# Hybrid transformer block: sparse, gated linear and cross attention, then feed-forward

A Trainium2 kernel in Tile, and a series of changes to it. Each change is traced through the code, then its result is given.

The kernel keeps most activations transposed, with features on partitions and 512 tokens on the free axis, and streams the large weight blocks through the `w`, `wh` and `wl` tiles as a high and a low float32r part. `mm3` multiplies three of the four part products into a PSUM bank, and `project` and `natural` run it over the contraction tiles. The stages follow one another: memory keys and values, four gated linear heads, compressed keys and values, eight sparse-attention heads, the output projection, cross-attention and the feed-forward loop. PE does matmuls and transposes, ScalarE the activations and high parts, VectorE the remaining arithmetic, and DMA moves weights, spills and outputs. Every SBUF and PSUM buffer is a tagged slot that a tile receives at its first write and gives up after its last read, and the semaphores derived from those reads and writes order the engines.

## The inputs

The reference program's inputs, by name, type and shape:

~~~text
x: float32 [1, 512, 2048]
mem: float32 [1, 256, 2048]
g_mix: float32 [1, 2048]
w_in: float32 [1, 2048, 5672]
b_nsa_gate: float32 [1, 24]
g_q: float32 [1, 128]
g_kc: float32 [1, 128]
g_ks: float32 [1, 128]
g_kw: float32 [1, 128]
pe_k: float32 [1, 32, 128]
pe_v: float32 [1, 32, 128]
w_ck1: float32 [1, 4096, 256]
w_ck2: float32 [1, 256, 128]
w_cv1: float32 [1, 4096, 256]
w_cv2: float32 [1, 256, 128]
g_nsa_out: float32 [1, 128]
w_gk2: float32 [1, 16, 512]
b_gk: float32 [1, 512]
g_gla_out: float32 [1, 256]
w_out: float32 [1, 2048, 2048]
g_cross: float32 [1, 2048]
g_mem: float32 [1, 2048]
w_cq: float32 [1, 2048, 512]
w_ck: float32 [1, 2048, 512]
w_cv: float32 [1, 2048, 512]
g_cq: float32 [1, 128]
g_ck: float32 [1, 128]
w_co: float32 [1, 512, 2048]
g_ffn: float32 [1, 2048]
w_gu: float32 [1, 2048, 11264]
w_down: float32 [1, 5632, 2048]
~~~

## The kernel

This version passes the check below.

~~~python
import math
from contextlib import ExitStack
import numpy as np
import concourse.bass as bass
import concourse.tile as tile
from concourse import mybir
from concourse._compat import with_exitstack
F32 = mybir.dt.float32
F32R = mybir.dt.float32r
U32 = mybir.dt.uint32
AF = mybir.ActivationFunctionType
OP = mybir.AluOpType
AX = mybir.AxisListType
T = 512
D = 2048
KT = D // 128
MEM = 256
NT = T // 128
D_FF = 5632
NF = D_FF // 128
FCH = 11
FT = NF // FCH
NH = 8
GH = 4
GATE_NORM = 16.0
EPS = 1e-6
HEAD_SCALE = 128.0 ** -0.5
LEVELS = (64, 32, 16, 8, 4, 2, 1)
POFF = (0, 128, 384, 768)
PTB = 1
TOFF = (0, 512, 896, 1152)
SV = {}
_n = 0
for _name, _w in (("g_mix", 16), ("g_cross", 16), ("g_mem", 16), ("g_ffn", 16), ("g_q", 1), ("g_kc", 1),
                  ("g_ks", 1), ("g_kw", 1), ("g_nsa", 1), ("g_gla", 2), ("b_gk", 4), ("g_cq", 1), ("g_ck", 1),
                  ("b_gate", 1), ("pe_k", 32), ("pe_v", 32), ("eps", 1), ("one", 1), ("valid", 4)):
    SV[_name] = (_n, _n + _w)
    _n += _w
NSV = _n
@with_exitstack
def hybrid_block(ctx: ExitStack, tc: tile.TileContext, x_t, mem_t, sv, cmat, mreset, umask, w_a, w_gate, w_b,
                 w_gk2, w_c1, w_c2, w_out, w_cq, w_ck, w_cv, w_co, w_gu, w_down, y_t):
    nc = tc.nc
    V, S, G, PE = nc.vector, nc.scalar, nc.gpsimd, nc.tensor
    pool = ctx.enter_context(tc.tile_pool(name="sb", bufs=1))
    dram = ctx.enter_context(tc.tile_pool(name="dram", bufs=12, space=bass.MemoryType.DRAM))
    psp = ctx.enter_context(tc.tile_pool(name="ps", bufs=1, space=bass.MemoryType.PSUM))
    def sb(shape, tag, bufs, dt=F32):
        return pool.tile(shape, dt, name=tag, tag=tag, bufs=bufs)
    def bank(tag="at"):
        return psp.tile([128, 512], F32, name=tag, tag=tag, bufs={"mm": 4, "at": 3, "o": 1}[tag])
    BUFS = {"X": 32, "U": 21, "Q": 4, "e": 2, "q1": 2, "sq": 3, "sh": 1, "sl": 1, "rs": 2, "nb": 1, "ss": 1}
    def row(tag, dt=F32):
        return sb([128, 512], tag, BUFS[tag], dt)
    mm = PE.matmul
    def split(hi, lo, src, gain=None):
        if gain is None:
            S.copy(hi, src)
            V.tensor_sub(lo, src, hi)
        else:
            S.activation(hi, src, AF.Copy, scale=gain)
            V.scalar_tensor_tensor(lo, src, gain, hi, op0=OP.mult, op1=OP.subtract)
    def split_row(src, gain=None, tag="X"):
        pair = row(tag, F32R), row(tag, F32R)
        split(*pair, src, gain)
        return pair
    class Weights:
        def __init__(self, src, cols):
            self.parts = []
            with tc.high_priority(offset=400):
                for a in range(0, cols, 1024):
                    b = min(a + 1024, cols)
                    raw = sb([128, 1024], "w", 3)
                    nc.sync.dma_start(raw[:, :b - a], src[:, a:b])
                    hi, lo = sb([128, 1024], "wh", 3, F32R), sb([128, 1024], "wl", 3, F32R)
                    split(hi[:, :b - a], lo[:, :b - a], raw[:, :b - a])
                    self.parts.append((hi, lo))
        def __call__(self, a, n):
            hi, lo = self.parts[a // 1024]
            c = a % 1024
            return hi[:, c:c + n], lo[:, c:c + n]
    def mm3(ps, lhs, rhs, start, stop):
        mm(ps, lhs[0], rhs[0], start=start, stop=False)
        mm(ps, lhs[0], rhs[1], start=False, stop=False)
        mm(ps, lhs[1], rhs[0], start=False, stop=stop)
    def part(pair, a, n):
        return pair[0][:, a:a + n], pair[1][:, a:a + n]
    vecs = pool.tile([128, NSV], F32, name="vecs")
    cm = pool.tile([128, 768], F32, name="cm")
    um = [row("U").bitcast(U32) for _ in range(2)]
    gk2 = row("U")[:16]
    reset = row("U")
    S.dma_start(vecs, sv)
    S.dma_start(cm, cmat)
    for i in range(2):
        S.dma_start(um[i], umask[:, 512 * i:512 * i + 512])
    S.dma_start(reset, mreset)
    S.dma_start(gk2, w_gk2)
    S.preload_act_table_set("natural_log_exp_and_others")
    ident = cm[:, 0:128]
    ones_r = pool.tile([128, 128], F32R, name="ones_r")
    dist, cdist = cm[:, 128:640], cm[:, 640:768]
    def vec(name, i=0, p=slice(0, 128)):
        a = SV[name][0] + i
        return vecs[p, a:a + 1]
    eps, one = vec("eps"), vec("one")
    S.activation(ones_r, ident, AF.Copy, bias=1.0, scale=0.0)
    gains = pool.tile([128, 2], F32, name="gains")
    V.tensor_scalar(gains[:, 0:1], vec("g_q"), -HEAD_SCALE, None, op0=OP.mult)
    V.tensor_scalar(gains[:, 1:2], vec("g_cq"), HEAD_SCALE, None, op0=OP.mult)
    g_q, g_cq = gains[:, 0:1], gains[:, 1:2]
    def inv_rms(dst, src, n, tmp):
        S.activation(dst, src, AF.Ln, bias=eps, scale=1.0 / n)
        S.activation(dst, dst, AF.Exp, scale=-0.5)
        S.activation(tmp, dst, AF.Square)
        V.scalar_tensor_tensor(tmp, src, n * EPS, tmp, op0=OP.add, op1=OP.mult)
        V.tensor_scalar(tmp, tmp, -0.5 / n, 1.5, op0=OP.mult, op1=OP.add)
        V.tensor_mul(dst, dst, tmp)
    def column_sums(sq, cols=T):
        hi, lo = row("sh", F32R)[:, :cols], row("sl", F32R)[:, :cols]
        split(hi, lo, sq)
        ps = bank()[:, :cols]
        mm(ps, ones_r, hi, start=True, stop=False)
        mm(ps, ones_r, lo, start=False, stop=True)
        return ps
    def token_norm(ss, n, cols=T):
        rs = row("rs")[:, :cols]
        inv_rms(rs, column_sums(ss, cols), n, row("sq")[:, :cols])
        return rs
    def token_norm_col(ss, n, tiles):
        ps = bank()
        for i in range(tiles):
            mm(ps[:, i:i + 1], ss[:, 128 * i:128 * i + 128], one, start=True, stop=True)
        rc = sb([128, 4], "rc", 2)[:, :tiles]
        inv_rms(rc, ps[:, :tiles], n, sb([128, 4], "rt", 1)[:, :tiles])
        return rc
    def head_norm(ps, rs, gain, dst, cols=T):
        q1 = row("q1")[:, :cols]
        V.tensor_mul(q1, ps, rs)
        sq = row("sq")[:, :cols]
        S.activation(sq, q1, AF.Square)
        pn = column_sums(sq, cols)
        r, t = row("sq")[:, :cols], row("sq")[:, :cols]
        inv_rms(r, pn, 128, t)
        if isinstance(dst, tuple):
            V.scalar_tensor_tensor(t, q1, gain, r, op0=OP.mult, op1=OP.mult)
            split(*dst, t)
        else:
            V.scalar_tensor_tensor(dst, q1, gain, r, op0=OP.mult, op1=OP.mult)
    def project(w, src, cols=T, m=128):
        ps = bank("mm")
        for kt in range(len(src)):
            mm3(ps[:m, :cols], w(m * kt, m), src[kt], start=kt == 0, stop=kt == len(src) - 1)
        return ps[:m, :cols]
    def natural(src, lhs, cols, dsts, scale):
        acc = [bank("mm") for _ in dsts]
        for kq in range(4):
            w = Weights(src[kq], 4 * cols)
            for k in range(4):
                kt = 4 * kq + k
                for i in range(len(dsts)):
                    mm3(acc[i][:, :cols], lhs(kt, i), w(cols * k, cols), start=kt == 0, stop=kt == KT - 1)
        for i, d in enumerate(dsts):
            r = scale() if i == 0 else r
            if isinstance(d, tuple):
                split(*d, acc[i][:, :cols], r[:, i:i + 1])
            else:
                S.activation(d, acc[i][:, :cols], AF.Copy, scale=r[:, i:i + 1])
    mg = []
    ssm = row("ss")
    for kq in range(4):
        t = sb([128, 1024], "w", 3)
        nc.sync.dma_start(t, mem_t[:, 1024 * kq:1024 * kq + 1024])
        for k2 in range(2):
            pair = row("X", F32R), row("X", F32R)
            for k in range(2):
                kt = 4 * kq + 2 * k2 + k
                p = part(pair, MEM * k, MEM)
                split(*p, t[:, MEM * (2 * k2 + k):MEM * (2 * k2 + k) + MEM], vec("g_mem", kt))
                mg.append(p)
            a = t[:, 512 * k2:512 * k2 + 512]
            if kq + k2 == 0:
                S.activation(ssm, a, AF.Square)
            else:
                sq = row("sq")
                S.activation(sq, a, AF.Square)
                V.tensor_add(ssm, ssm, sq)
    sm_ = ssm[:, :MEM]
    def mem_scale():
        V.tensor_add(sm_, sm_, ssm[:, MEM:])
        return token_norm_col(sm_, D, 2)
    cv = [row("U") for _ in range(2)]
    natural(w_cv, lambda kt, i: part(mg[kt], 128 * i, 128), 512, cv, mem_scale)
    rsm = token_norm(sm_, D, MEM)
    ck = [row("U") for _ in range(2)]
    for h in range(4):
        ps = project(Weights(w_ck[h], 2048), mg, MEM)
        head_norm(ps, rsm, vec("g_ck"), ck[h // 2][:, MEM * (h % 2):MEM * (h % 2) + MEM], MEM)
    memkv = []
    for t in ck + cv:
        d = dram.tile([128, 512], F32, name="memkv")
        nc.sync.dma_start(d, t)
        memkv.append(d)
    xg = []
    ss = row("ss")
    vl = []
    acc = [bank("mm") for _ in range(NT)]
    for kt in range(KT):
        if kt % 4 == 0:
            w = Weights(w_b[0, kt // 4], 2048)
        xr = row("U")
        nc.sync.dma_start(xr, x_t[:, kt, :])
        xt = split_row(xr, vec("g_mix", kt))
        xg.append(xt)
        if kt == 0:
            S.activation(ss, xr, AF.Square)
        else:
            sq = row("sq")
            S.activation(sq, xr, AF.Square)
            V.tensor_add(ss, ss, sq)
        for i in range(NT):
            mm3(acc[i], part(xt, 128 * i, 128), w(512 * (kt % 4), 512), start=kt == 0, stop=kt == KT - 1)
    rs = token_norm(ss, D)
    rc = token_norm_col(ss, D, NT)
    vl.append([row("U") for _ in range(NT)])
    for i in range(NT):
        V.tensor_scalar(vl[0][i], acc[i], rc[:, i:i + 1], None, op0=OP.mult)
    def x_lhs(kt, i):
        return part(xg[kt], 128 * i, 128)
    def in_tile(n):
        return project(Weights(w_a[n], 2048), xg)
    ga = row("U")
    gates = pool.tile([128, NT, 24], F32, name="gates")
    ps = project(Weights(w_gate, 56 * KT), xg, m=56)
    V.tensor_mul(ga[:56], ps, rs[:56])
    sg = row("q1")
    V.tensor_scalar(sg[32:56], ga[32:56], vec("b_gate", p=slice(32, 56)), None, op0=OP.add)
    S.activation(sg[32:56], sg[32:56], AF.Exp, scale=-1.0)
    V.tensor_scalar(sg[32:56], sg[32:56], 1.0, None, op0=OP.add)
    V.reciprocal(sg[32:56], sg[32:56])
    pg = bank()
    for i in range(NT):
        PE.transpose(pg[:, 24 * i:24 * i + 24], sg[32:56, 128 * i:128 * i + 128], ident[32:56, 32:56])
    V.tensor_copy(gates, pg[:, :24 * NT].rearrange("p (i h) -> p i h", h=24))
    gcmp = gates.rearrange("p i (h b) -> p i h b", b=3)[:, :, :, 0]
    va = SV["valid"][0]
    V.tensor_mul(gcmp, gcmp, vecs[:, va:va + NT][:, :, None].to_broadcast([128, NT, NH]))
    mix = [None] * KT
    def gla_prepare(h):
        q, k = row("Q"), row("Q")
        ps = in_tile(2 * h)
        V.scalar_tensor_tensor(q, ps, HEAD_SCALE, rs, op0=OP.mult, op1=OP.mult)
        ps = in_tile(2 * h + 1)
        V.tensor_mul(k, ps, rs)
        return q, k
    def gla_head(h, q, k):
        c, u = row("U"), row("U")
        pz = bank()
        mm(pz, gk2[:, 128 * h:128 * h + 128], ga[:16], start=True, stop=True)
        b = vec("b_gk", h)
        t1 = row("sq")
        S.activation(t1, pz, AF.Abs, bias=b)
        S.activation(t1, t1, AF.Exp, scale=-1.0)
        S.activation(t1, t1, AF.Ln, bias=one)
        la = row("q1")
        V.tensor_scalar(la, pz, b, 0.0, op0=OP.add, op1=OP.min)
        V.tensor_sub(la, la, t1)
        V.tensor_tensor_scan(c, reset, la, 0.0, op0=OP.mult, op1=OP.add)
        e64 = sb([128, 8], "e64", 2)
        e128 = sb([128, 4], "e128", 2)
        c8 = c.rearrange("p (n s) -> p n s", s=64)
        V.tensor_copy(e64, c8[:, :, 63])
        V.tensor_sub(u.rearrange("p (n s) -> p n s", s=64), e64[:, :, None].to_broadcast([128, 8, 64]), c8)
        at = sb([128, 1280], "P", 2)
        G.memset(at[:, :512], 0.0)
        diag = at[:, :512].rearrange("p (j i) -> p j i", i=128)
        def place(n, ps):
            m = um[n // 4][:, 128 * (n % 4):128 * (n % 4) + 128][:, None, :].to_broadcast([128, NT, 128])
            V.copy_predicated(diag, m, ps.rearrange("p (j i) -> p j i", i=128))
        ps = bank()
        for j in range(NT):
            b = slice(128 * j, 128 * j + 128)
            mm(ps[:, b], k[:, b], q[:, b], start=True, stop=True)
        place(7, ps)
        def level(s, ex):
            def v(t):
                return t.rearrange("p (n t s) -> p n t s", t=2, s=s)
            V.tensor_mul(v(ex)[:, :, 0], v(k)[:, :, 0], v(ex)[:, :, 0])
            V.tensor_mul(v(ex)[:, :, 1], v(q)[:, :, 1], v(ex)[:, :, 1])
            return ex
        for n, s in enumerate(LEVELS):
            ex = row("e")
            e4 = ex.rearrange("p (n t s) -> p n t s", t=2, s=s)
            if s == 64:
                src = [u.rearrange("p (n t s) -> p n t s", t=2, s=s), c.rearrange("p (n t s) -> p n t s", t=2, s=s)]
                sign = 1.0
            else:
                c3 = c.rearrange("p (n s) -> p n s", s=2 * s)
                V.tensor_sub(ex.rearrange("p (n s) -> p n s", s=2 * s), c3,
                             c3[:, :, s - 1:s].to_broadcast([128, T // (2 * s), 2 * s]))
                src = [e4, e4]
                sign = -1.0
            S.activation(e4[:, :, 0], src[0][:, :, 0], AF.Exp, scale=sign / GATE_NORM)
            S.activation(e4[:, :, 1], src[1][:, :, 1], AF.Exp, scale=1.0 / GATE_NORM)
            qk = level(s, ex)
            ps = bank()
            for j in range(NT):
                b = slice(128 * j, 128 * j + 128)
                mm(ps[:, b], qk[:, b], qk[:, b], start=True, stop=True)
            place(n, ps)
        for s, e in ((128, e64), (256, e128)):
            half = s // 2
            ev = e.rearrange("p (n t) -> p n t", t=2)
            cv_ = c.rearrange("p (n t s) -> p n t s", t=2, s=half)[:, :, 1]
            uv_ = u.rearrange("p (n t s) -> p n t s", t=2, s=half)[:, :, 0]
            shp = [128, T // s, half]
            V.tensor_add(cv_, cv_, ev[:, :, 0:1].to_broadcast(shp))
            V.tensor_add(uv_, uv_, ev[:, :, 1:2].to_broadcast(shp))
            if s == 128:
                V.tensor_add(e128, ev[:, :, 0], ev[:, :, 1])
            ex = row("e")
            e4 = ex.rearrange("p (n t s) -> p n t s", t=2, s=s)
            S.activation(e4[:, :, 0], u.rearrange("p (n t s) -> p n t s", t=2, s=s)[:, :, 0], AF.Exp,
                         scale=1.0 / GATE_NORM)
            S.activation(e4[:, :, 1], c.rearrange("p (n t s) -> p n t s", t=2, s=s)[:, :, 1], AF.Exp,
                         scale=1.0 / GATE_NORM)
            qk = level(s, ex)
            ps = bank()
            if s == 128:
                mm(ps[:, 0:128], qk[:, 0:128], qk[:, 128:256], start=True, stop=True)
                mm(ps[:, 128:256], qk[:, 256:384], qk[:, 384:512], start=True, stop=True)
                V.tensor_copy(at[:, 512:640], ps[:, 0:128])
                V.tensor_copy(at[:, 1152:1280], ps[:, 128:256])
            else:
                mm(ps[:, 0:256], qk[:, 0:128], qk[:, 256:512], start=True, stop=True)
                mm(ps[:, 256:512], qk[:, 128:256], qk[:, 256:512], start=True, stop=True)
                V.tensor_copy(at[:, 640:1152], ps)
        return at
    def gla_out(h, at):
        off = (512, 896, 1152)
        os = []
        pn = None
        for m in range(2):
            o = bank("at" if m else "o")
            col = 256 * (h % 2) + 128 * m
            for j in range(NT):
                v = vl[h // 2][j][:, col:col + 128]
                mm(o[:, 128 * j:128 * j + 128], v, at[:, 128 * j:128 * j + 128], start=j == 0, stop=j in (0, 3))
                if j < 3:
                    n = 128 * (3 - j)
                    mm(o[:, 128 * j + 128:512], v, at[:, off[j]:off[j] + n], start=j == 0, stop=False)
            os.append(o)
        sq, s1 = row("sq"), row("sq")
        S.activation(sq, os[0], AF.Square)
        S.activation(s1, os[1], AF.Square)
        V.tensor_add(sq, sq, s1)
        pn = column_sums(sq)
        r = row("sq")
        inv_rms(r, pn, 256, row("sq"))
        for m in range(2):
            t = row("U")
            V.scalar_tensor_tensor(t, os[m], vec("g_gla", m), r, op0=OP.mult, op1=OP.mult)
            d = dram.tile([128, 512], F32, name="gla")
            nc.sync.dma_start(d, t)
            mix[8 + 2 * h + m] = d
    for h in range(GH):
        q, k = gla_prepare(h)
        if h == 2:
            vl.append([row("U") for _ in range(NT)])
            natural(w_b[1], x_lhs, 512, vl[1], lambda: rc)
        at = gla_head(h, q, k)
        gla_out(h, at)
    def compress(which, us, pe):
        acc = bank()
        for lu in range(4):
            w = Weights(w_c1[which, lu], 2048)
            blk = row("U").rearrange("p (l n) -> p l n", n=64)
            G.memset(blk, 0.0)
            a = SV[pe][0] + 8 * lu
            p8 = vecs[:, a:a + 8][:, :, None].to_broadcast([128, 8, 31])
            for kv in range(2):
                src = us[kv].rearrange("p (n l) -> p l n", l=16)
                l0 = 8 * (lu % 2)
                n0 = lu // 2
                V.tensor_add(blk[:, :, 32 * kv:32 * kv + 31], src[:, l0:l0 + 8, n0:n0 + 31], p8)
            pair = split_row(blk.rearrange("p l n -> p (l n)"), tag="U")
            for l in range(8):
                mm3(acc[:64, :256], part(pair, 64 * l, 64), w(256 * l, 256),
                    start=lu == 0 and l == 0, stop=lu == 3 and l == 7)
        pre = acc[:64, :256]
        h1 = row("nb")[:64, :256]
        S.activation(h1, pre, AF.Exp, scale=-1.0)
        V.tensor_scalar(h1, h1, 1.0, None, op0=OP.add)
        V.reciprocal(h1, h1)
        V.tensor_mul(h1, pre, h1)
        pt = bank()
        for m in range(2):
            PE.transpose(pt[:, 64 * m:64 * m + 64], h1[:, 128 * m:128 * m + 128], ident[:64, :64])
        ht = sb([128, 2, 64], "ht", 1)
        V.tensor_copy(ht, pt[:, :128].rearrange("p (m n) -> p m n", n=64))
        return ht
    def short_rows(n):
        us = []
        for kv in range(2):
            ps = in_tile(n + kv)
            u = row("U")
            V.tensor_mul(u, ps, rs)
            us.append(u)
        return us
    c2 = row("U").rearrange("p (a m d) -> p a m d", a=2, m=2)
    nc.sync.dma_start(c2, w_c2)
    kc = pool.tile([128, 64], F32R, name="kch"), pool.tile([128, 64], F32R, name="kcl")
    ht = compress(0, short_rows(8), "pe_k")
    pk = bank()
    for m in range(2):
        mm(pk[:, :64], c2[:, 0, m, :], ht[:, m, :], start=m == 0, stop=m == 1)
    sk = sb([128, 64], "sk", 1)
    S.activation(sk, pk[:, :64], AF.Square)
    pn = column_sums(sk, 64)
    rk = sb([128, 64], "rk", 1)
    inv_rms(rk, pn[:, :64], 128, sk)
    V.scalar_tensor_tensor(sk, pk[:, :64], vec("g_kc"), rk, op0=OP.mult, op1=OP.mult)
    split(*kc, sk)
    vc = pool.tile([32, 256], F32R, name="vch"), pool.tile([32, 256], F32R, name="vcl")
    ht = compress(1, short_rows(10), "pe_v")
    pv = bank()
    for kv in range(2):
        for m in range(2):
            mm(pv[:32, 128 * kv:128 * kv + 128], ht[:, m, 32 * kv:32 * kv + 32], c2[:, 1, m, :],
               start=m == 0, stop=m == 1)
    split(*vc, pv[:32, :256])
    keys = [[None, None], [None, None]]
    for b in range(2):
        for kv in range(2):
            ps = in_tile(12 + 2 * b + kv)
            keys[b][kv] = row("U", F32R), row("U", F32R)
            head_norm(ps, rs, vec(("g_ks", "g_kw")[b]), keys[b][kv])
    vsw = [(row("U", F32R), row("U", F32R)) for _ in range(NT)]
    natural(w_b[2], x_lhs, 512, vsw, lambda: rc)
    def nsa_head(h):
        kv = h // 4
        slope = 2.0 ** -(h + 1)
        qn = row("Q", F32R), row("Q", F32R)
        head_norm(in_tile(16 + h), rs, g_q, qn)
        nb = row("nb")
        V.tensor_scalar(nb, dist, slope, None, op0=OP.mult)
        sm = sb([128, 3, NT], "sm", 2)
        mn = sb([128, 3, NT], "mn", 2)
        psc = bank()
        for i in range(NT):
            mm3(psc[:, 32 * i:32 * i + 32], part(qn, 128 * i, 128), part(kc, 32 * kv, 32), start=True, stop=True)
        pc = sb([128, NT, 32], "pc", 2)
        V.scalar_tensor_tensor(pc.rearrange("p i n -> p (i n)"), cdist, slope, psc[:, :128], op0=OP.mult, op1=OP.add)
        V.tensor_reduce(mn[:, 0, :], pc, axis=AX.X, op=OP.min)
        V.tensor_sub(pc, mn[:, 0, :][:, :, None].to_broadcast([128, NT, 32]), pc)
        S.activation(pc, pc, AF.Exp)
        V.reduce_sum(sm[:, 0, :], pc, axis=AX.X)
        ps_ = []
        for b in range(2):
            p = sb([128, 1280], "P", 2)
            for i in range(NT):
                n = 128 * (i + 1)
                s = bank()
                mm3(s[:, :n], part(qn, 128 * i, 128), part(keys[b][kv], 0, n), start=True, stop=True)
                pi = p[:, POFF[i]:POFF[i] + n]
                V.tensor_tensor_reduce(pi, s[:, :n], nb[:, 512 - n:], scale=1.0, scalar=3e38, op0=OP.add,
                                       op1=OP.min, accum_out=mn[:, 1 + b, i:i + 1])
                S.activation(pi, pi, AF.Exp, bias=mn[:, 1 + b, i:i + 1], scale=-1.0,
                             accum_out=sm[:, 1 + b, i:i + 1])
            ps_.append(p)
        cf = sb([128, 3, NT], "cf", 2)
        V.reciprocal(cf, sm)
        V.tensor_mul(cf, cf, gates[:, :, 3 * h:3 * h + 3].rearrange("p i b -> p b i"))
        V.tensor_mul(pc, pc, cf[:, 0, :][:, :, None].to_broadcast([128, NT, 32]))
        pct = bank()
        for i in range(NT):
            PE.transpose(pct[:32, 128 * i:128 * i + 128], pc[:, i, :], ident)
        pcs = row("e", F32R)[:32], row("e", F32R)[:32]
        split(*pcs, pct[:32])
        o = bank("o")
        mm3(o, part(vc, 128 * kv, 128), pcs, start=True, stop=False)
        for b in range(2):
            for i in range(NT):
                n = 128 * (i + 1)
                pi = ps_[b][:, POFF[i]:POFF[i] + n]
                V.tensor_scalar(pi, pi, cf[:, 1 + b, i:i + 1], None, op0=OP.mult)
            pt = sb([128, 1280], "PH", PTB, F32R), sb([128, 1280], "PL", PTB, F32R)
            for j in range(NT):
                n = 128 * (NT - j)
                tp = bank()
                for i in range(j, NT):
                    PE.transpose(tp[:, 128 * (i - j):128 * (i - j) + 128],
                                 ps_[b][:, POFF[i] + 128 * j:POFF[i] + 128 * j + 128], ident)
                split(*part(pt, TOFF[j], n), tp[:, :n])
                mm3(o[:, 128 * j:], part(vsw[j], 256 * b + 128 * kv, 128), part(pt, TOFF[j], n),
                    start=False, stop=b == 1 and j == NT - 1)
        sq = row("sq")
        S.activation(sq, o, AF.Square)
        pn = column_sums(sq)
        r = row("sq")
        inv_rms(r, pn, 128, row("sq"))
        mix[h] = row("U")
        V.scalar_tensor_tensor(mix[h], o, vec("g_nsa"), r, op0=OP.mult, op1=OP.mult)
    for h in range(NH):
        nsa_head(h)
    for m in range(8):
        ps = in_tile(24 + m)
        r1, e = row("q1"), row("e")
        V.tensor_mul(r1, ps, rs)
        S.activation(e, r1, AF.Exp, scale=-1.0)
        V.tensor_scalar(e, e, 1.0, None, op0=OP.add)
        V.reciprocal(e, e)
        V.tensor_mul(r1, r1, e)
        t = row("U")
        nc.sync.dma_start(t, mix[8 + m])
        V.tensor_mul(t, t, r1)
        mix[8 + m] = t
    def residual(m, ps, xr, ss):
        V.tensor_add(xr, ps, xr)
        if m == 0:
            S.activation(ss, xr, AF.Square)
        else:
            sq = row("sq")
            S.activation(sq, xr, AF.Square)
            V.tensor_add(ss, ss, sq)
    mixp = [split_row(t) for t in mix]
    xs = []
    for m in range(KT):
        t = row("U")
        nc.sync.dma_start(t, x_t[:, m, :])
        xs.append(t)
    ss = row("ss")
    x1g = []
    for m in range(KT):
        ps = project(Weights(w_out[m], 2048), mixp)
        residual(m, ps, xs[m], ss)
        x1g.append(split_row(xs[m], vec("g_cross", m)))
    rs = token_norm(ss, D)
    ckt, cv = [row("U") for _ in range(2)], [row("U") for _ in range(2)]
    for t, d in zip(ckt + cv, memkv):
        nc.sync.dma_start(t, d)
    ck = [ckt[h // 2][:, MEM * (h % 2):MEM * (h % 2) + MEM] for h in range(4)]
    cq = []
    for h in range(4):
        ps = project(Weights(w_cq[h], 2048), x1g)
        t = row("Q")
        head_norm(ps, rs, g_cq, t)
        cq.append(t)
    oc = []
    for h in range(4):
        sm = sb([128, 3, NT], "sm", 2)
        mn = sb([128, 3, NT], "mn", 2)
        halves = []
        for a in range(2):
            s = bank()
            for i in range(2):
                mm(s[:, MEM * i:MEM * i + MEM], cq[h][:, 128 * (2 * a + i):128 * (2 * a + i) + 128], ck[h],
                   start=True, stop=True)
            p = row("e")
            V.tensor_reduce(mn[:, 0, 2 * a:2 * a + 2], s.rearrange("p (i n) -> p i n", i=2), axis=AX.X, op=OP.max,
                            negate=True)
            for i in range(2):
                j = 2 * a + i
                S.activation(p[:, MEM * i:MEM * i + MEM], s[:, MEM * i:MEM * i + MEM], AF.Exp,
                             bias=mn[:, 0, j:j + 1], scale=1.0, accum_out=sm[:, 0, j:j + 1])
            V.reciprocal(mn[:, 1, 2 * a:2 * a + 2], sm[:, 0, 2 * a:2 * a + 2])
            for i in range(2):
                j = 2 * a + i
                pi = p[:, MEM * i:MEM * i + MEM]
                V.tensor_scalar(pi, pi, mn[:, 1, j:j + 1], None, op0=OP.mult)
            halves.append(p)
        o = bank("o")
        for b in range(2):
            tp = bank()
            for i in range(NT):
                c = MEM * (i % 2) + 128 * b
                PE.transpose(tp[:, 128 * i:128 * i + 128], halves[i // 2][:, c:c + 128], ident)
            pt = row("U")
            (S.copy if b else V.tensor_copy)(pt, tp)
            mm(o, cv[b][:, 128 * h:128 * h + 128], pt, start=b == 0, stop=b == 1)
        oc.append(split_row(o))
    ss = row("ss")
    x2g = []
    for mq in range(4):
        w = Weights(w_co[mq], 2048)
        for mi in range(4):
            m = 4 * mq + mi
            ps = bank("mm")
            for h in range(4):
                mm3(ps, w(512 * h + 128 * mi, 128), oc[h], start=h == 0, stop=h == 3)
            residual(m, ps, xs[m], ss)
            x2g.append(split_row(xs[m], vec("g_ffn", m)))
    rs = token_norm(ss, D)
    def gate_up(f):
        pg = project(Weights(w_gu[2 * f], 2048), x2g)
        pu = project(Weights(w_gu[2 * f + 1], 2048), x2g)
        g1, s1 = row("q1"), row("sq")
        V.tensor_mul(g1, pg, rs)
        S.activation(s1, g1, AF.Silu)
        V.tensor_mul(s1, s1, rs)
        V.tensor_mul(g1, pu, s1)
        c, i = divmod(f, FT)
        if i == 0 and c % 2 == 0:
            return split_row(g1, tag="U")
        t = sb([128, 1280], ("P", "P", "PH", "PL")[i], 2 if i < 2 else PTB, F32R)
        pair = t[:, :512], t[:, 512:1024]
        split(*pair, g1)
        return pair
    def down(c, hs):
        for mq in range(4):
            w = Weights(w_down[c, mq], 2048)
            for mi in range(4):
                m = 4 * mq + mi
                ps = bank("mm")
                for f in range(FT):
                    mm3(ps, w(512 * mi + 128 * f, 128), hs[f], start=f == 0, stop=f == FT - 1)
                V.tensor_add(xs[m], ps, xs[m])
                if c == FCH - 1:
                    nc.sync.dma_start(y_t[m], xs[m])
    hs = []
    for f in range(NF):
        hs.append(gate_up(f))
        if f % FT == 0 and f:
            down(f // FT - 1, hs[f - FT:f])
    down(FCH - 1, hs[-FT:])
_OUT = (16, 128, 512)
def _a_tiles(w):
    k, n = w.shape
    return np.ascontiguousarray(w.reshape(k // 128, 128, n // 128, 128).transpose(2, 1, 0, 3)).reshape(
        n // 128, 128, k)
def _b_group(w):
    return np.ascontiguousarray(w.reshape(4, 4, 128, w.shape[1]).transpose(0, 2, 1, 3)).reshape(4, 128, -1)
def _constants():
    f = np.float32
    p = np.arange(128)
    cm = np.zeros((128, 768), f)
    cm[:, 0:128] = np.eye(128, dtype=f)
    d = p[:, None] + 384 - np.arange(512)[None, :]
    cm[:, 128:640] = np.where(d >= 0, d, 1e33)
    reset = np.zeros((128, 512), f)
    reset[:] = np.arange(512) % 64 != 0
    t = p[:, None, None] + 128 * np.arange(4)[None, :, None]
    n = np.arange(32)[None, None, :]
    cd = np.where((t >= 16 * n + 31) & (n < 31), t - (16 * n + 15.5), 1e33)
    cm[:, 640:768] = cd.reshape(128, 128)
    j, i = p[:, None], p[None, :]
    um = np.zeros((128, 8, 128), np.uint32)
    for a, s in enumerate(LEVELS):
        um[:, a] = (j // (2 * s) == i // (2 * s)) & (j % (2 * s) < s) & (i % (2 * s) >= s)
    um[:, 7] = j == i
    return cm, reset, um.reshape(128, 1024)
def _pack(inputs):
    a = {k: np.asarray(v) for k, v in inputs.items()}
    f = np.float32
    w_in = a["w_in"][0]
    cols = {}
    o = 0
    for name, n in (("q", 1024), ("k_c", 256), ("v_c", 256), ("k_s", 256), ("v_s", 256), ("k_w", 256), ("v_w", 256),
                    ("g", 24), ("q_l", 512), ("k_l", 512), ("v_l", 1024), ("a_l", 16), ("r_l", 1024)):
        cols[name] = w_in[:, o:o + n]
        o += n
    tiles = []
    for h in range(GH):
        tiles += [cols["q_l"][:, 128 * h:128 * h + 128], cols["k_l"][:, 128 * h:128 * h + 128]]
    for name in ("k_c", "v_c", "k_s", "k_w", "q", "r_l"):
        tiles.append(cols[name])
    w_a = _a_tiles(np.concatenate(tiles, axis=1))
    wg = np.zeros((D, 56), f)
    wg[:, 0:16] = cols["a_l"]
    wg[:, 32:56] = cols["g"]
    w_gate = np.ascontiguousarray(wg.reshape(KT, 128, 56).transpose(1, 0, 2)).reshape(128, KT * 56)
    w_b = np.stack([_b_group(cols["v_l"][:, :512]), _b_group(cols["v_l"][:, 512:]),
                    _b_group(np.concatenate([cols["v_s"], cols["v_w"]], axis=1))])
    def col(v):
        return v.reshape(-1, 128).T
    sv = np.zeros((128, NSV), f)
    def put(name, v):
        s = SV[name]
        sv[:, s[0]:s[1]] = v
    for name in ("g_mix", "g_cross", "g_mem", "g_ffn", "g_q", "g_kc", "g_ks", "g_kw", "b_gk", "g_cq", "g_ck"):
        put(name, col(a[name][0]))
    put("g_nsa", col(a["g_nsa_out"][0]))
    put("g_gla", col(a["g_gla_out"][0]))
    sv[32:56, SV["b_gate"][0]] = a["b_nsa_gate"][0]
    put("pe_k", a["pe_k"][0].T)
    put("pe_v", a["pe_v"][0].T)
    put("eps", 1e-6)
    put("one", 1.0)
    put("valid", (np.arange(128)[:, None] + 128 * np.arange(4)[None, :] >= 31).astype(f))
    def c1(w):
        return np.ascontiguousarray(w.reshape(4, 8, 128, 256).transpose(0, 2, 1, 3)).reshape(4, 128, 2048)
    def c2(w):
        return w.reshape(2, 128, 128).transpose(1, 0, 2)
    gu = a["w_gu"][0]
    wgu = np.ascontiguousarray(gu.reshape(KT, 128, 2, NF, 128).transpose(3, 2, 1, 0, 4)).reshape(2 * NF, 128, 2048)
    dn = a["w_down"][0]
    wdn = np.ascontiguousarray(dn.reshape(FCH, FT, 128, 4, 4, 128).transpose(0, 3, 2, 4, 1, 5)).reshape(
        FCH, 4, 128, 2048)
    co = np.ascontiguousarray(a["w_co"][0].reshape(4, 128, 4, 512).transpose(2, 1, 0, 3)).reshape(4, 128, 2048)
    cm, reset, um = _constants()
    return {
        "x_t": np.ascontiguousarray(a["x"][0].T.reshape(KT, 128, T).transpose(1, 0, 2)),
        "mem_t": np.ascontiguousarray(a["mem"][0].T.reshape(KT, 128, MEM).transpose(1, 0, 2)).reshape(128, KT * MEM),
        "sv": sv, "cmat": cm, "mreset": reset, "umask": um, "w_a": w_a, "w_gate": w_gate, "w_b": w_b,
        "w_gk2": np.ascontiguousarray(a["w_gk2"][0]),
        "w_c1": np.stack([c1(a["w_ck1"][0]), c1(a["w_cv1"][0])]),
        "w_c2": np.ascontiguousarray(np.stack([c2(a["w_ck2"][0]), c2(a["w_cv2"][0])], axis=1)),
        "w_out": _a_tiles(a["w_out"][0]), "w_cq": _a_tiles(a["w_cq"][0]), "w_ck": _a_tiles(a["w_ck"][0]),
        "w_cv": _b_group(a["w_cv"][0]), "w_co": co, "w_gu": wgu, "w_down": wdn,
    }
def kernel(**inputs):
    import concourse.bacc as bacc
    from concourse.bass_utils import run_bass_kernel_spmd
    arrays = _pack(inputs)
    nc = bacc.Bacc("TRN2", target_bir_lowering=False, num_devices=1)
    args = [nc.dram_tensor(k, v.shape, mybir.dt.from_np(v.dtype), kind="ExternalInput").ap()
            for k, v in arrays.items()]
    args.append(nc.dram_tensor("out_0_dram", _OUT, F32, kind="ExternalOutput").ap())
    with tile.TileContext(nc) as tc:
        hybrid_block(tc, *args)
    r = run_bass_kernel_spmd(nc, [arrays], core_ids=[0])
    y = r.results[0]["out_0_dram"].reshape(D, T)
    return np.ascontiguousarray(y.T).reshape(1, T, D)
~~~

## The check

Each version is built for the chip and then run in the instruction-level simulator with its race detector on. The run must end, and the outputs must be finite and agree with the reference within bounds. A version can fail by a data race (a PSUM bank conflict among them), a semaphore race, a deadlock, NaN or inf, wrong values, a read of memory that it has not written, or a refusal by the build. The simulator fills memory that was never written with NaN and refuses most reads of bytes that still belong to an earlier tile. Tile gives a tile its slot at its first write; tiles of one tag take their slots in the order in which the code first writes them, while other ready work may be reordered; a deadlock over slots is found when the kernel is built.

## Change 1, to the kernel above

~~~diff
--- before.py
+++ after.py
@@ -48,7 +48,7 @@
     def sb(shape, tag, bufs, dt=F32):
         return pool.tile(shape, dt, name=tag, tag=tag, bufs=bufs)
     def bank(tag="at"):
-        return psp.tile([128, 512], F32, name=tag, tag=tag, bufs={"mm": 4, "at": 3, "o": 1}[tag])
+        return psp.tile([128, 512], F32, name=tag, tag=tag, bufs=4)
     BUFS = {"X": 32, "U": 21, "Q": 4, "e": 2, "q1": 2, "sq": 3, "sh": 1, "sl": 1, "rs": 2, "nb": 1, "ss": 1}
     def row(tag, dt=F32):
         return sb([128, 512], tag, BUFS[tag], dt)
@@ -341,7 +341,7 @@
         os = []
         pn = None
         for m in range(2):
-            o = bank("at" if m else "o")
+            o = bank()
             col = 256 * (h % 2) + 128 * m
             for j in range(NT):
                 v = vl[h // 2][j][:, col:col + 128]
@@ -477,8 +477,7 @@
             PE.transpose(pct[:32, 128 * i:128 * i + 128], pc[:, i, :], ident)
         pcs = row("e", F32R)[:32], row("e", F32R)[:32]
         split(*pcs, pct[:32])
-        o = bank("o")
-        mm3(o, part(vc, 128 * kv, 128), pcs, start=True, stop=False)
+        pts = []
         for b in range(2):
             for i in range(NT):
                 n = 128 * (i + 1)
@@ -492,7 +491,13 @@
                     PE.transpose(tp[:, 128 * (i - j):128 * (i - j) + 128],
                                  ps_[b][:, POFF[i] + 128 * j:POFF[i] + 128 * j + 128], ident)
                 split(*part(pt, TOFF[j], n), tp[:, :n])
-                mm3(o[:, 128 * j:], part(vsw[j], 256 * b + 128 * kv, 128), part(pt, TOFF[j], n),
+            pts.append(pt)
+        o = bank()
+        mm3(o, part(vc, 128 * kv, 128), pcs, start=True, stop=False)
+        for b in range(2):
+            for j in range(NT):
+                col = 256 * b + 128 * kv
+                mm3(o[:, 128 * j:], part(vsw[j], col, 128), part(pts[b], TOFF[j], 128 * (NT - j)),
                     start=False, stop=b == 1 and j == NT - 1)
         sq = row("sq")
         S.activation(sq, o, AF.Square)
@@ -569,7 +574,7 @@
                 pi = p[:, MEM * i:MEM * i + MEM]
                 V.tensor_scalar(pi, pi, mn[:, 1, j:j + 1], None, op0=OP.mult)
             halves.append(p)
-        o = bank("o")
+        o = bank()
         for b in range(2):
             tp = bank()
             for i in range(NT):
~~~

The change gives every PSUM tag four banks, moves all `o` accumulators into `at`, and makes `nsa_head` build both branches' transposed probabilities in `pts` before accumulating into `o`. Two things are to be checked: whether the four `at` slots cover each `o` together with the other banks live beside it, and whether the `PH` and `PL` slots can hold what `pts` keeps until its matmuls.

All three former callers of `bank("o")` now call `bank()`, so PSUM holds four `mm` and four `at` banks, eight in all. In `gla_out` two `os` banks and the one in `column_sums` use three `at` slots. In `nsa_head`, branch 1 transposes into four `tp` banks, j from 0 to 3, before the first write of `o`. `o` is therefore a fifth `at` tile and needs one of those `tp` banks released by its `split`.

`pt` is taken from `PH` and `PL` with `PTB = 1`. Branch 0's pair fills the only slots, and `pts` keeps it for the matmuls into `o`. Branch 1's first `split` writes a new `PH` tile, so it needs that same slot.

In head 0 the circle closes. Four `tp` banks hold all four `at` slots and wait for their splits. The splits wait for the one `PH` slot. That slot is freed only by branch 0's `mm3` calls into `o`. `o` comes after the four `tp` banks in first-write order and waits for an `at` slot. Nothing can move, so the kernel deadlocks.

Verdict: it deadlocks.

Result: the version deadlocked.

~~~text
DeadlockException: Deadlock detected!
Tile nb_4514 (needed by I-4515, InstTensorScalarPtr from kernel.py::446) is waiting for a slot of tag 'nb' (without tag= or offset=, a tile's tag is its name) of pool 'sb' (bufs=1); all of that tag's slots are held by nb_4240.
Tile PH_4084 (needed by I-4091, InstTensorCopy from kernel.py::58) is waiting for a slot of tag 'PH' (without tag= or offset=, a tile's tag is its name) of pool 'sb' (bufs=1); all of that tag's slots are held by PH_4056.
Tile at_4108 (needed by I-4109, InstMatmult from kernel.py::83) is waiting for a slot of tag 'at' (without tag= or offset=, a tile's tag is its name) of pool 'ps' (bufs=4); all of that tag's slots are held by at_4086, at_4093, at_4099, at_4104.
[cut]
~~~

## Change 2, to the kernel above

~~~diff
--- before.py
+++ after.py
@@ -388,7 +388,7 @@
                 mm3(acc[:64, :256], part(pair, 64 * l, 64), w(256 * l, 256),
                     start=lu == 0 and l == 0, stop=lu == 3 and l == 7)
         pre = acc[:64, :256]
-        h1 = row("nb")[:64, :256]
+        h1 = sb([64, 256], "h1", 1)
         S.activation(h1, pre, AF.Exp, scale=-1.0)
         V.tensor_scalar(h1, h1, 1.0, None, op0=OP.add)
         V.reciprocal(h1, h1)
@@ -440,7 +440,7 @@
     def nsa_head(h):
         kv = h // 4
         slope = 2.0 ** -(h + 1)
-        qn = row("Q", F32R), row("Q", F32R)
+        qn = row("U", F32R), row("U", F32R)
         head_norm(in_tile(16 + h), rs, g_q, qn)
         nb = row("nb")
         V.tensor_scalar(nb, dist, slope, None, op0=OP.mult)
~~~

The change gives `h1` in `compress` its own one-slot tag in place of `nb`, and takes the `qn` pair in `nsa_head` from `U` rather than `Q`. Two things are to be checked: whether the 21 slots of `U` cover `qn` beside the live `keys`, `vsw` and `mix` tiles for every head, and whether SBUF has room for the added `h1` tile.

When `nsa_head` starts, `keys` holds four pairs and `vsw` four pairs, 16 `U` tiles. Each head adds a `qn` pair, last read by the score matmuls into `s`, and then `mix[h]`, which is computed from `o` and so follows those reads. At head 3 the count is 16 + 3 `mix` + 2 `qn` = 21. Head 3 is the last reader of the `kv` = 0 keys, four tiles, so heads 4 to 7 start from 12. At head 7 the count is 12 + 7 + 2 = 21. Both peaks equal the 21 slots, and `qn` has left its slots before `mix[3]` and `mix[7]` are first written.

The `row` tags have 70 slots of 2 KiB, 140 KiB per partition. The nine weight tiles take 36 KiB, `P`, `PH` and `PL` 20 KiB, `cm` 3 KiB, and the small tiles under 7 KiB, together under 206 KiB. `h1` adds 256 × 4 bytes, 1 KiB. The Trainium skill's page "SBUF — State Buffer" leaves about 208 KiB usable, so it fits. One slot suffices, since the transposes in `compress` finish with `h1` before the second call writes its own.

Verdict: it passes the check.

Result: the version passed the check.

## Change 3, to the kernel above

~~~diff
--- before.py
+++ after.py
@@ -543,7 +543,7 @@
     cq = []
     for h in range(4):
         ps = project(Weights(w_cq[h], 2048), x1g)
-        t = row("Q")
+        t = row("U")
         head_norm(ps, rs, g_cq, t)
         cq.append(t)
     oc = []
@@ -569,7 +569,7 @@
                 pi = p[:, MEM * i:MEM * i + MEM]
                 V.tensor_scalar(pi, pi, mn[:, 1, j:j + 1], None, op0=OP.mult)
             halves.append(p)
-        o = bank("o")
+        o = bank()
         for b in range(2):
             tp = bank()
             for i in range(NT):
~~~

The change takes the four `cq` tiles of cross-attention from `U` rather than `Q`, and allocates that stage's `o` accumulator from the `at` tag. Two things are to be checked: whether the three `at` slots cover `o` together with the `s` and `tp` banks around it, and whether the 21 slots of `U` cover `cq` beside `xs`, `ckt`, `cv` and `pt`.

Each cross-attention head first writes two `s` banks, then `tp`, `o` and a second `tp`. The `s` banks are read out by the reduce and the `AF.Exp` calls, and the first `tp` is copied into `pt` before `o` gets its first matmul. In code order `o` and one `tp` bank must stand together, so three `at` slots suffice.

At the `cq` loop, `U` holds 16 `xs`, two `ckt` and two `cv` tiles. `cq[0]` takes slot 21, and `cq[1]` is a 22nd tile. The `xs` tiles wait for `residual`, which needs `oc`. `cv` is read with `pt`, a later `U` tile. `ckt[0]` is still read with `cq[1]`, and `ckt[1]` with `cq[2]`.

Only `cq[0]` remains. Its readers write head 0's `s` banks, which follow the `column_sums` bank of `cq[3]` in `at` order. That bank needs a `q1` tile for `cq[3]`. Both `q1` slots are held by `cq[1]` and `cq[2]`, because `head_norm` reads `q1` in the instruction that writes the `U` tile. `cq[1]` has no slot and `cq[2]` stands behind it, so the circle closes in a deadlock.

Verdict: it deadlocks.

Result: the version deadlocked.

~~~text
DeadlockException: Deadlock detected!
Tile U_8006 (needed by I-8026, InstTensorScalarPtr from kernel.py::149) is waiting for a slot of tag 'U' (without tag= or offset=, a tile's tag is its name) of pool 'sb' (bufs=21); all of that tag's slots are held by U_6705, U_6707, U_6709, U_6711, U_6713, U_6715, U_6717, U_6719, U_6721, U_6723, U_6725, U_6727, U_6729, U_6731, U_6733, U_6735, U_7855, U_7856, U_7857, U_7858, U_7924.
Tile q1_8171 (needed by I-8172, InstTensorTensor from kernel.py::139) is waiting for a slot of tag 'q1' (without tag= or offset=, a tile's tag is its name) of pool 'sb' (bufs=2); all of that tag's slots are held by q1_8007, q1_8089.
[cut]
~~~

## Change 4, to the kernel above

~~~diff
--- before.py
+++ after.py
@@ -48,7 +48,7 @@
     def sb(shape, tag, bufs, dt=F32):
         return pool.tile(shape, dt, name=tag, tag=tag, bufs=bufs)
     def bank(tag="at"):
-        return psp.tile([128, 512], F32, name=tag, tag=tag, bufs={"mm": 4, "at": 3, "o": 1}[tag])
+        return psp.tile([128, 512], F32, name=tag, tag=tag, bufs=4)
     BUFS = {"X": 32, "U": 21, "Q": 4, "e": 2, "q1": 2, "sq": 3, "sh": 1, "sl": 1, "rs": 2, "nb": 1, "ss": 1}
     def row(tag, dt=F32):
         return sb([128, 512], tag, BUFS[tag], dt)
~~~

The change replaces the per-tag PSUM buffer counts in `bank` with four for every tag. Two things are to be checked: whether the banks reserved for `mm`, `at` and `o` together fit in PSUM, and whether each accumulator in `gla_out`, `nsa_head` and cross-attention keeps its bank until its last read under the new counts.

`psp` serves three tags: `mm` in `project`, `natural` and the loops that call `bank("mm")` directly, `at` as the default of `bank`, and `o` in `gla_out`, `nsa_head` and cross-attention. A tile is `[128, 512]` F32, 2 KiB per partition. The Trainium skill's page "PSUM — Partial Sum Buffer" gives each partition eight banks of 2 KiB, so every tile fills a whole bank. The printed counts 4 + 3 + 1 used exactly eight. With `bufs=4` for each of the three tags the pool asks for 3 × 4 = 12 banks, four more than the memory has.

In `gla_out` and `nsa_head` the accumulator is last read by `V.scalar_tensor_tensor`, and in cross-attention by `split_row(o)`. A slot is passed on only after that read, and no tag has fewer slots than before, so the hold on each accumulator stays intact.

What breaks is the reservation itself. The pool's space is the sum over its tags, fixed before any instruction runs, and twelve banks cannot be placed in eight. The build refuses the pool.

Verdict: the build refuses it.

Result: the version was refused by the build.

~~~text
ValueError: Not enough space for pool "ps" with 24 kb per partition, max_allocated=0 in MemoryType.PSUM. There was 8 banks left
  Pool allocated at kernel.py:47
  line 720, in kernel: hybrid_block(tc, *args)
~~~

## Change 5, to the kernel above

~~~diff
--- before.py
+++ after.py
@@ -247,7 +247,7 @@
     V.tensor_mul(gcmp, gcmp, vecs[:, va:va + NT][:, :, None].to_broadcast([128, NT, NH]))
     mix = [None] * KT
     def gla_prepare(h):
-        q, k = row("Q"), row("Q")
+        q, k = row("U"), row("U")
         ps = in_tile(2 * h)
         V.scalar_tensor_tensor(q, ps, HEAD_SCALE, rs, op0=OP.mult, op1=OP.mult)
         ps = in_tile(2 * h + 1)
@@ -341,7 +341,7 @@
         os = []
         pn = None
         for m in range(2):
-            o = bank("at" if m else "o")
+            o = bank()
             col = 256 * (h % 2) + 128 * m
             for j in range(NT):
                 v = vl[h // 2][j][:, col:col + 128]
~~~

The change takes `q` and `k` in `gla_prepare` from `U` rather than `Q`, and allocates both accumulators in `gla_out` from `at`. Two things are to be checked: whether the 21 slots of `U` cover `q` and `k` beside the masks, `ga`, `vl`, `c`, `u` and `t`, and whether the three `at` slots cover both `os` banks and the bank that `column_sums` needs.

Through the linear-attention stage `U` keeps two `um` tiles, `gk2`, `reset` and `ga`, five in all. `vl[0]` adds four, `q` and `k` two, and `c` and `u` two, so heads 0 and 1 need 13. `q` and `k` are last read by `level` at `s` = 256, before `gla_out`. Head 2 adds the four tiles of `vl[1]`. Even with `vl[0]` and both `t` tiles of head 1 still counted, that is 13 + 4 + 2 = 19. Each `t` is freed by its own DMA to DRAM. The 21 slots cover the stage.

Before `gla_out`, the last `ps` bank of `gla_head` is emptied by `V.tensor_copy(at[:, 640:1152], ps)`. Then `os[0]`, `os[1]` and the bank in `column_sums` are first written in that order, three tiles for three `at` slots. `inv_rms` turns the third into `r` without another bank, and the two `V.scalar_tensor_tensor` calls then finish with `os`. The following head's `pz` stands behind them and holds nothing that they need, so every slot is returned.

Verdict: it passes the check.

Result: the version passed the check.

## Change 6, to the kernel above

~~~diff
--- before.py
+++ after.py
@@ -569,7 +569,7 @@
                 pi = p[:, MEM * i:MEM * i + MEM]
                 V.tensor_scalar(pi, pi, mn[:, 1, j:j + 1], None, op0=OP.mult)
             halves.append(p)
-        o = bank("o")
+        o = bank()
         for b in range(2):
             tp = bank()
             for i in range(NT):
~~~

The change allocates the cross-attention accumulator `o` from the `at` tag instead of the one-slot `o` tag. Two things are to be checked: whether the three `at` slots let `o`, both `tp` banks and the next head's `s` banks obtain their slots in code order, and whether the partial sum in `o` stays intact between its two matmuls while the second `tp` is filled.

In one head the `at` tiles are first written in the order `s`, `s`, `tp`, `o`, `tp`. Each `s` is read only by its reduce and two `AF.Exp` calls, which precede the transposes. The first `tp` is copied into `pt`, and the first matmul into `o` reads that `pt`. At the second `tp` only `o` must remain, so two slots are in use. `xs`, `ckt` and `cv` hold 20 `U` tiles, leaving one for `pt`. The second `pt` takes it after the first matmul, which already has its `at` slot. The next head's `s` banks follow: the third slot is free for one, and the copy of the second `tp` frees another, so no bank waits on a later one.

`o` is read by `split_row(o)` after both matmuls, so its slot is not passed on between them. Each `bank` tile is 2 KiB, one whole bank. The Trainium skill's page "PSUM — Partial Sum Buffer" says that a starting matmul clears written-bits only in its own bank. Transposes into the second `tp` leave `o`'s bits set, and the matmul with `start=b == 0` false adds to the partial sum.

Verdict: it passes the check.

Result: the version passed the check.

## Change 7, on top of change 5

~~~diff
--- before.py
+++ after.py
@@ -247,7 +247,7 @@
     V.tensor_mul(gcmp, gcmp, vecs[:, va:va + NT][:, :, None].to_broadcast([128, NT, NH]))
     mix = [None] * KT
     def gla_prepare(h):
-        q, k = row("U"), row("U")
+        q, k = row("Q"), row("Q")
         ps = in_tile(2 * h)
         V.scalar_tensor_tensor(q, ps, HEAD_SCALE, rs, op0=OP.mult, op1=OP.mult)
         ps = in_tile(2 * h + 1)
~~~

The change returns `q` and `k` in `gla_prepare` to the `Q` tag, while both accumulators in `gla_out` stay in `at`. Two things are to be checked: whether the three `at` slots hold both `os` banks until their last reads while `column_sums` obtains its own, and whether the four `Q` slots cover the `q` and `k` tiles of consecutive heads and the later `qn` pairs.

In the version it starts from, `gla_out` already calls `o = bank()` for both values of `m`. `os[0]` and `os[1]` take two `at` slots, and both are read by `AF.Square` and later by `V.scalar_tensor_tensor` with `r`. Between those reads `column_sums` writes one further bank, the third of three. `inv_rms` reads that bank into `r` and takes no other, so the final reads of `os` can run. The following head's `pz` is first written after all three and takes a slot that they return.

`gla_prepare` writes two `Q` tiles per head, and `level` at `s` = 256 is their last reader, inside the same head's `gla_head`. Four slots hold two heads, and a third head's pair needs only reads coded before it. `qn` also takes two per head and is last read by the score matmuls with `keys`, before the next head's pair is coded. The four `cq` tiles then fill the four slots exactly, because the last `qn` pair ended in `nsa_head`. No `Q` tile waits on a later one.

Verdict: it passes the check.

Result: the version passed the check.
